# A change to a kernel

A Trainium2 kernel in Tile for eight cores. Each change is traced through the code before it is run; then its result is given, and at the end why.

## The inputs

From the reference program:

~~~python
D_MODEL = 1024
BATCH = 1
SEQ = 256
DEPTH = 2
N_A_LAYERS = DEPTH // 2
N_B_LAYERS = DEPTH - N_A_LAYERS
HGRN_EXPAND = 128
HGRN_HEADS = D_MODEL // HGRN_EXPAND
HGRN_DK = HGRN_EXPAND
HGRN_DV = D_MODEL // HGRN_HEADS
HGRN_D_KEY = HGRN_HEADS * HGRN_DK
HGRN_D_VAL = HGRN_HEADS * HGRN_DV
HGRN_CHUNK = 64
NSA_HEADS = 16
NSA_KV_HEADS = 4
NSA_GROUP = NSA_HEADS // NSA_KV_HEADS
NSA_HEAD_DIM = D_MODEL // NSA_HEADS
NSA_Q_WIDTH = NSA_HEADS * NSA_HEAD_DIM
N_BRANCH = 3
CMP_BLOCK = 32
CMP_STRIDE = 16
CMP_HIDDEN = 256
SEL_BLOCK = 64
N_SELECT = 16
WINDOW = 512
Q_BLOCK = 128
ROPE_THETA = 10000.0
FFN_HIDDEN = -(-8 * D_MODEL // (3 * 256)) * 256
EPS = 1e-6
NEG_INF = -1e30
FORCE_SCORE = 1e9
kernel_name = 'yoco_hgrn2_nsa_hybrid'
_drawn_inputs = setup_float32
def setup_float32(seed: int = 0) -> dict:
    key = jax.random.key(0)
    ks = jax.random.split(key, 24)
    D = D_MODEL
    def nrm(k, shape, scale):
        return jax.random.normal(k, shape, jnp.float32) * scale
    def gain(k, shape):
        return 1.0 + nrm(k, shape, 0.02)
    return {
        'x': nrm(ks[0], (BATCH, SEQ, D), 1.0),
        'c': nrm(ks[1], (BATCH, D), 1.0),
        'ada_w': nrm(ks[2], (2 * DEPTH, D, 3 * D), 0.5 * D ** -0.5),
        'ada_b': nrm(ks[3], (2 * DEPTH, 3 * D), 0.02),
        'norm_mix': gain(ks[4], (DEPTH, D)),
        'norm_ffn': gain(ks[5], (DEPTH, D)),
        'hgrn_w_in': nrm(ks[6], (N_A_LAYERS, D, 2 * HGRN_D_KEY + 2 * HGRN_D_VAL), D ** -0.5),
        'hgrn_lower_bounds': nrm(ks[7], (N_A_LAYERS, HGRN_D_KEY), 0.5),
        'hgrn_out_norm': gain(ks[8], (N_A_LAYERS, HGRN_DV)),
        'hgrn_w_out': nrm(ks[9], (N_A_LAYERS, HGRN_D_VAL, D), HGRN_D_VAL ** -0.5),
        'kv_ada_w': nrm(ks[10], (D, 2 * D), 0.5 * D ** -0.5),
        'kv_ada_b': nrm(ks[11], (2 * D,), 0.02),
        'kv_norm': gain(ks[12], (D,)),
        'nsa_w_kv': nrm(ks[13], (D, 2 * N_BRANCH * NSA_KV_HEADS * NSA_HEAD_DIM), D ** -0.5),
        'nsa_k_norm': gain(ks[14], (N_BRANCH, NSA_HEAD_DIM)),
        'cmp_pos': nrm(ks[15], (2, CMP_BLOCK, NSA_HEAD_DIM), 0.1),
        'cmp_w1': nrm(ks[16], (2, CMP_BLOCK * NSA_HEAD_DIM, CMP_HIDDEN), (CMP_BLOCK * NSA_HEAD_DIM) ** -0.5),
        'cmp_w2': nrm(ks[17], (2, CMP_HIDDEN, NSA_HEAD_DIM), CMP_HIDDEN ** -0.5),
        'nsa_w_q': nrm(ks[18], (N_B_LAYERS, D, NSA_Q_WIDTH + N_BRANCH * NSA_HEADS), D ** -0.5),
        'nsa_q_norm': gain(ks[19], (N_B_LAYERS, NSA_HEAD_DIM)),
        'nsa_w_out': nrm(ks[20], (N_B_LAYERS, NSA_Q_WIDTH, D), NSA_Q_WIDTH ** -0.5),
        'ffn_w_in': nrm(ks[21], (DEPTH, D, 2 * FFN_HIDDEN), D ** -0.5),
        'ffn_w_out': nrm(ks[22], (DEPTH, FFN_HIDDEN, D), FFN_HIDDEN ** -0.5),
    }
def setup_float32(seed=0):
    import zlib
    import numpy as np
    out = dict(_drawn_inputs(seed))
    spreads = {}
    factors = {'norm_mix': 8.0,
     'norm_ffn': 6.905,
     'hgrn_out_norm': 8.0,
     'kv_ada_b': 8.0,
     'kv_norm': 24.347,
     'nsa_k_norm': 23.483,
     'cmp_pos': 26.454,
     'nsa_q_norm': 23.612}
    for name, (base, spread) in spreads.items():
        noise = np.random.default_rng([zlib.crc32(name.encode()), seed]).standard_normal(out[name].shape)
        drawn = base * np.exp(spread * noise) if base else spread * noise
        out[name] = __import__('jax').numpy.asarray(drawn.astype(out[name].dtype))
    for name, factor in factors.items():
        out[name] = (out[name] * factor).astype(out[name].dtype)
    return out
def setup_inputs():
    return {k: jnp.asarray(v).astype(jnp.bfloat16) for k, v in setup_float32(0).items()}
~~~

## The kernel

This version passes the check below. Parts that the changes do not touch are left out, as marked.

~~~python
import numpy as np
from concourse import mybir
import concourse.bass as bass
F32 = mybir.dt.float32
F16 = mybir.dt.float16
BF = mybir.dt.bfloat16
AF = mybir.ActivationFunctionType
OP = mybir.AluOpType
AX = mybir.AxisListType
G8 = [list(range(8))]
EPS = 1e-6
NEG = -1e30
LE, SI = "natural_log_exp_and_others", "silu_and_others"
def input_shard_spec():
    c = ("core_a", "core_b", "hbm")
    return {
        "c": (None, c),
        "ada_w": (None, c, None),
        "kv_ada_w": (c, None),
        "hgrn_w_out": (None, None, c),
        "nsa_w_out": (None, None, c),
        "ffn_w_out": (None, c, None),
    }
def host_tables():
# ... lines 25 to 45 left out
    ident = np.eye(128, dtype=np.float32)
    bf = np.concatenate([lm.reshape(128, 384), cm.reshape(128, 64), tri, tri], axis=1).astype(ml_dtypes.bfloat16)
    f32 = np.concatenate([cos.reshape(128, 64), sin.reshape(128, 64), -sin.reshape(128, 64), valid], axis=1).astype(np.float32)
    return ident.astype(ml_dtypes.bfloat16), np.ascontiguousarray(bf), np.ascontiguousarray(f32)
def kernel(tc, ins, outs):
    nc = tc.nc
    E_ = mybir.EngineType
    tabs = [nc.inline_tensor(a, name=f"tab{i}") for i, a in enumerate(host_tables())]
    with tc.sbuf_pool(name="w", bufs=1) as wp, tc.sbuf_pool(name="s", bufs=1) as sp, tc.psum_pool(name="ps", bufs=1) as pp:
        with tc.manual_schedule(engines={E_.PE, E_.Activation, E_.DVE, E_.Pool, E_.SP}):
            spec = [("mr0", [128, 8, 16], F32), ("mr1", [128, 8, 32], F32), ("mr2", [128, 8, 32], F32), ("mr3", [128, 8, 32], F32)]
            spec += [(f"st{i}", [128, 8, 2], F32) for i in range(3)]
            spec += [(f"{n}{h}", [128, 8, 128], F16) for n in ("oG", "xG0", "rcv0", "xG1", "oH", "xG2", "rcv1") for h in "ab"]
            spec += [(f"outg{h}", [128, 8, 128], BF) for h in "ab"]
            dst = {n: sp.tile(shp, dt, name=n) for n, shp, dt in spec}
            with tc.collective(replica_groups=G8, shared_outs=[d[:] for d in dst.values()], sems=len(dst)) as cc:
                body(tc, nc, ins, outs, tabs, wp, sp, pp, cc, dst, dict(zip(dst, cc.sems)))
def body(tc, nc, ins, outs, tabs, wp, sp, pp, cc, dst, sems):
    V, S, PE, PO, SY = nc.vector, nc.scalar, nc.tensor, nc.gpsimd, nc.sync
    out = outs[0]
    def sb(shape, dt, name, tag=None):
        return sp.tile(shape, dt, name=name, tag=tag or name)
    def bank(i, shape, dt=F32):
        return pp.tile(shape, dt, name=f"bank{i}", tag=f"b{i}")
    def load(dst, src, after=None, eng=SY):
        i = eng.dma_start(out=dst, in_=src)
        if after is not None:
            tc.add_manual_dep(i.ins, after.ins.name, mybir.DependencyInfo(mybir.DependencyClass.Sync, mybir.DependencyReason.DATA), reason="load order")
        return i
# ... lines 75 to 77 left out
    ada2 = [wp.tile([128, 2, 3072], BF, name=f"ada{i}", tag=f"ada{i}") for i in range(2)]
# ... lines 79 to 91 left out
    hw = wp.tile([128, 8, 4, 128], BF, name="hw", tag="hw")
    hsrc = ins["hgrn_w_in"][0].rearrange("(k p) (q h c) -> p k q h c", p=128, q=4, h=8)
    def load_hw(q, k0, k1, after=None):
        load(hw[:, k0:k1, q], hsrc[:, k0:k1, q, bass.ds(pid, 1), :].rearrange("p k h c -> p k (h c)"), after=after)
# ... lines 96 to 106 left out
    A = sb([128, 3, 128], F16, "A")
# ... lines 108 to 111 left out
    PO.memset(pc[:], 0.0)
    vcz = sb([64, 128], F16, "vcz")
    PO.memset(vcz[:], 0.0)
    KKl = sb([128, 2, 288], F16, "KKl")
    PO.memset(KKl[:], 0.0)
    hcv = sb([128, 2, 64], F16, "hcv")
    PO.memset(hcv[:], 0.0)
    kcT = sb([128, 2, 16], F16, "kcT")
    PO.memset(kcT[:], 0.0)
    junk = [bank(7, [128, 512])]
    def W(n, c=512):
        for _ in range(n):
            PE.matmul(junk[0][:, 0:c], wsrc[:, 0:128], wsrc[:, 0:c], start=True, stop=True)
    def allgather(name, src, pat="R p f -> S p R f"):
        d = dst[name]
        n = cc.remote_dma_broadcast_einops(d[:], src[:], remote_sem=sems[name], repeat=pat)
        cc.wait_inc(sems[name], n, acquire=[d[:]])
        return d
    def gather2(name, src):
        return [allgather(name + "ab"[h], src[h]) for h in range(2)]
    def alltoall(name, src):
        d = dst[name]
        n = cc.remote_dma_broadcast_einops(d[:], src[:], remote_sem=sems[name], rearrange="R p S f -> S p R f")
        cc.wait_inc(sems[name], n, acquire=[d[:]])
        return d
# ... lines 137 to 149 left out
    def modpart(bk, cols):
        ps = bank(bk, [128, len(cols), 2])
        for i, (w, j) in enumerate(cols):
            PE.matmul(ps[:, i], w[:, j * 128:(j + 1) * 128], chl[:], start=True, stop=True)
        return ps
    ps0 = modpart(0, [(ada[0], j) for j in range(16)])
    mp0 = sb([128, 16], F32, "mp0")
    i_mp0 = V.tensor_reduce(mp0[:], ps0[:], axis=AX.X, op=OP.add)
    mr0 = allgather("mr0", mp0)
    PO.tensor_copy(id16[:], idb[:])
    W(3)
# ... lines 161 to 163 left out
    wkv = wp.tile([128, 8, 6, 64], BF, name="wkv")
    ksrc = ins["nsa_w_kv"].rearrange("(k p) (j h c) -> p k j h c", p=128, j=6, h=4)
    wq = wp.tile([128, 8, 128], BF, name="wq")
    wg48 = wp.tile([128, 8, 48], BF, name="wg48")
    def load_wkv(lo, hi, after=None):
        for s_, j in list(enumerate((2, 4, 0, 1, 3, 5)))[lo:hi]:
            load(wkv[:, :, s_], ksrc[:, :, j, bass.ds(pid // 2, 1), :].rearrange("p k h c -> p k (h c)"), after=after)
            after = None
    cw2 = wp.tile([128, 2, 2, 64], BF, name="cw2")
# ... lines 173 to 181 left out
    hwo = wp.tile([128, 8, 128], BF, name="hwo")
# ... lines 183 to 185 left out
    def load_fwi(l, ts=(0, 1), after=None):
        if len(fwi) == l:
            fwi.append(wp.tile([128, 8, 2, 352], BF, name=f"fwi{l}", tag="fwi0"))
        for t in ts:
            load(fwi[l][:, :, t], fsrc[l][:, :, t, bass.ds(pid, 1), :].rearrange("p k h m -> p k (h m)"), after=after)
    def load_fwo(l, after=None):
        wo = wp.tile([128, 3, 1024], BF, name=f"fwo{l}", tag="fwo0")
        load(wo[:, 0:2], ins["ffn_w_out"][l, 0:256].rearrange("(m p) d -> p m d", p=128), after=after)
        load(wo[0:96, 2], ins["ffn_w_out"][l, 256:352])
        fwo.append(wo)
    load_fwi(0)
    ss0 = sb([128, 2, 2], F32, "ss0")
    r0 = sb([128, 2], F32, "r0")
# ... lines 199 to 216 left out
    for k in range(8):
        for j in range(2):
            PE.matmul(psx[k // 2][:, k % 2, j * 128:(j + 1) * 128], xt[:, j, k * 128:(k + 1) * 128], dgx[:, j], start=True, stop=True)
    psv2 = bank(5, [128, 2, 128], BF)
    for j in range(2):
# ... lines 222 to 224 left out
    m0 = sb([128, 16], F32, "m0")
    V.tensor_reduce(m0[:], mr0[:].rearrange("p r c -> p c r"), axis=AX.X, op=OP.add)
    V.tensor_tensor(m0[:], m0[:], vT[:, 0:16], OP.add)
    gs0 = sb([128, 8], F32, "gs0")
# ... lines 229 to 236 left out
    def proj(bk, q):
        ps = bank(bk, [128, 256])
        for k in (0, 2, 1, 3, 4, 6, 5, 7):
            PE.matmul(ps[:], hw[:, k, q], hT[:, k], start=(k == 0), stop=(k == 7))
        return ps
    psf = proj(0, 1)
    psq = proj(6, 0)
# ... lines 244 to 258 left out
    N = Nx[:, 1:257]
    V.tensor_tensor_scan(N, ones2[:], spf[:], 0.0, OP.mult, OP.add)
    S.activation(cq[:], cq[:], AF.Exp, scale=-1.0)
    P = sb([128, 256], F32, "P")
# ... lines 263 to 267 left out
    X = sb([128, 8, 256], F16, "X", "D4")
    Dl = sb([128, 6, 256], F32, "Dl", "G6")
    spz = sb([128, 256], F32, "spz")
    def levels(eng, lo, hi):
        for l in range(lo, hi):
            b = (32, 16, 8, 4, 2, 1)[l]
            n = 128 // b
            gv = N.rearrange("p (n t b) -> p n t b", t=2, b=b)
            pv = P[:].rearrange("p (n t b) -> p n t b", t=2, b=b)
            dv = Dl[:, l].rearrange("p (n t b) -> p n t b", t=2, b=b)
            gm = gv[:, :, 0, b - 1:b].to_broadcast([128, n, b])
            eng.tensor_tensor(dv[:, :, 0], pv[:, :, 0], gm, OP.subtract)
            eng.tensor_tensor(dv[:, :, 1], gm, gv[:, :, 1], OP.subtract)
    def times_q(lo, hi):
        for l in range(lo, hi):
            b = 128 >> l
            xv = X[:, l].rearrange("p (n t b) -> p n t b", t=2, b=b)[:, :, 1]
            V.tensor_tensor(xv, xv, qb[:].rearrange("p (n t b) -> p n t b", t=2, b=b)[:, :, 1], OP.mult)
# ... lines 286 to 304 left out
    psD = bank(4, [128, 6, 2, 32])
    PE.matmul(psA[:, 0:128], X[:, 0, 0:128], X[:, 0, 128:256], start=True, stop=True)
    for j in range(2):
        PE.matmul(psA[0:64, 128 + j * 64:192 + j * 64], X[:, 1, j * 128:j * 128 + 64], X[:, 1, j * 128 + 64:j * 128 + 128], start=True, stop=True)
    W(3)
    for n in range(4):
        PE.matmul(psA[64 * (n % 2):64 * (n % 2) + 32, 256 + 32 * (n // 2):288 + 32 * (n // 2)], X[:, 2, n * 64:n * 64 + 32], X[:, 2, n * 64 + 32:n * 64 + 64], start=True, stop=True)
    for lv in (0, 1, 5, 2, 3, 4):
        for blk in range(8):
            j, i = blk // 4, blk % 4
            a, b = (X[:, 3 + lv], X[:, 3 + lv]) if lv < 5 else (kb[:], qb[:])
            PE.matmul(psD[32 * i:32 * i + 32, lv, j], a[:, blk * 32:blk * 32 + 32], b[:, blk * 32:blk * 32 + 32], start=True, stop=True)
    psm1 = modpart(2, [(ada[0], j) for j in range(16, 24)] + [(ada[1], j) for j in range(24)])
    vv = sb([128, 2, 128], F16, "vv")
# ... lines 319 to 330 left out
    with nc.allow_low_precision("sum of disjoint masked terms"):
        V.tensor_reduce(Ds[:].rearrange("p j t -> p (j t)"), Dm[:].rearrange("p l t -> p t l"), axis=AX.X, op=OP.add)
    for i in range(4):
        eng = V.tensor_copy if i % 2 else S.copy
        eng(A[32 * i:32 * i + 32, 0::2, 32 * i:32 * i + 32], Ds[32 * i:32 * i + 32])
    mp1 = sb([128, 32], F32, "mp1")
    i_mp1 = V.tensor_reduce(mp1[:], psm1[:], axis=AX.X, op=OP.add)
    mr1 = allgather("mr1", mp1)
    load_wkv(0, 1, i_mp1)
    S.activation(cg[:], cg[:], AF.Exp, scale=-1.0)
# ... lines 341 to 345 left out
    pso = bank(3, [128, 256])
    PE.matmul(pso[:, 0:128], vv[:, 0], A[:, 0], start=True, stop=True)
    PE.matmul(pso[:, 128:256], vv[:, 0], A[:, 1], start=True, stop=False)
    PE.matmul(pso[:, 128:256], vv[:, 1], A[:, 2], start=False, stop=True)
    sqo = sb([128, 256], BF, "sqo")
    og = sb([128, 256], F32, "og")
    rbo = sb([128, 256], F32, "rbo")
    oT = [sb([128, 128], F16, f"oT{h}") for h in range(2)]
    tk = [slice(0, 128), slice(128, 256)]
    psr = [bank((4, 6)[h], [128, 128]) for h in range(2)]
    for h in range(2):
        S.activation(sqo[:, tk[h]], pso[:, tk[h]], AF.Square)
        PE.matmul(psr[h][:], onesb, sqo[:, tk[h]], start=True, stop=True)
    V.tensor_tensor(og[:], pso[:], sgg[:], OP.mult)
    for h in range(2):
# ... lines 361 to 366 left out
    nwo = wp.tile([128, 8, 128], BF, name="nwo")
    nsrc = ins["nsa_w_out"][0].rearrange("(k p) c -> p k c", p=128)
    load(nwo[:, 0:4], nsrc[:, 0:4])
    md = sb([128, 112], F32, "md")
    V.tensor_reduce(md[:, 16:48], mr1[:].rearrange("p r c -> p c r"), axis=AX.X, op=OP.add)
    V.tensor_tensor(md[:, 16:48], md[:, 16:48], vT[:, 16:48], OP.add)
    gates = sb([128, 4], F32, "gates")
# ... lines 374 to 376 left out
    def scale_shift(i, sc, sh, gn):
        V.scalar_tensor_tensor(gsc[:, i], md[:, sc:sc + 8], 1.0, vT[:, gn:gn + 8], OP.add, OP.mult)
        V.tensor_copy(shc[:, i], md[:, sh:sh + 8])
# ... lines 380 to 382 left out
    def ffn_scaled(l, i, plan):
        if plan[0] is None:
            fws.append(wp.tile([128, 8, 704], F16, name=f"fws{l}", tag="ada0"))
        for k, eng in plan[1:]:
            src = fwi[l][:, k].rearrange("p t m -> p (t m)")
            if eng is S:
                S.activation(fws[l][:, k], src, AF.Copy, scale=gsc[:, i, k:k + 1])
            else:
                eng.tensor_scalar(fws[l][:, k], src, gsc[:, i, k:k + 1], None, OP.mult)
    fws = []
    ffn_scaled(0, 0, [None, (0, S), (1, V), (2, V), (3, V)])
    xh = [[sb([128, 128], F16, f"xh{i}{h}") for h in range(2)] for i in range(3)]
    toks = [slice(0, 128), slice(128, 256)]
    def new_x(ps, gi, xi, fill=None, between=None):
        gt = gates[:, gi:gi + 1]
        xg = []
        for h in range(2):
            if h == 1 and between is not None:
                between()
            V.scalar_tensor_tensor(xh[xi][h][:], ps[h][:], gt, xT[:, toks[h]] if xi == 0 else xh[xi - 1][h][:], OP.mult, OP.add)
            xg.append(allgather(f"xG{xi}" + "ab"[h], xh[xi][h]))
        sqh = sb([128, 256], BF, f"sqh{xi}", "sqh")
        pss = bank(6, [128, 2])
# ... lines 406 to 409 left out
        for h in range(2):
            PE.matmul(pss[:, h:h + 1], sqh[:, toks[h]], onesb[:, 0:1], start=True, stop=True)
        ssp = sb([128, 2], F32, f"ssp{xi}")
        i_s = S.copy(ssp[:], pss[:])
        st = allgather(f"st{xi}", ssp)
        if fill is not None:
            fill(1)
        return xg, st, (i_s if xi == 2 else i_)
    def rms(st, xi):
        r = sb([128, 2], F32, f"rx{xi}")
        V.tensor_reduce(r[:], st[:].rearrange("p r c -> p c r"), axis=AX.X, op=OP.add)
        S.activation(r[:], r[:], AF.Ln, scale=1.0 / 1024, bias=eps[:])
        S.activation(r[:], r[:], AF.Exp, scale=-0.5)
        return r
    def outproj(w, src, gi, xi, fill=None):
        ps = [bank((0, 1)[h], [128, 128]) for h in range(2)]
        for h in range(2):
            for k in range(8):
                PE.matmul(ps[h][:], w[:, k], src[h][:, k], start=(k == 0), stop=(k == 7))
        return new_x(ps, gi, xi, fill)
    bps = {}
    def ffn_bias(l, i, ms):
        if l not in bps:
            bps[l] = bank(2, [128, 3, 2, 64])
        for m in ms:
            M = 128 if m < 2 else 96
# ... lines 436 to 445 left out
    def fill0(part):
        if part == 0:
            ffn_scaled(0, 0, [1, (4, V), (5, V), (6, V), (7, V)])
            ffn_bias(0, 0, (0, 1))
            bc0.append(ffn_bias(0, 0, (2,)))
# ... lines 451 to 467 left out
    kvada = wp.tile([128, 2048], BF, name="kvada")
# ... lines 469 to 472 left out
    def ffn(l, xg, st, i, bc, mid):
# ... lines 474 to 482 left out
        for h in range(2):
            for m in range(3):
                M = 128 if m < 2 else 96
                ps = bank(3 * h + m, [128, 2, 128])
                for t in range(2):
                    for k in range(8):
                        PE.matmul(ps[0:M, t], fws[l][:, k, t * 352 + m * 128:t * 352 + m * 128 + M], xg[h][:, k], start=(k == 0), stop=(k == 7))
                pab[h, m] = ps
                if h == 0 and m == 2:
                    PE.matmul(prb[:], onesb, dg[:].rearrange("p a b -> p (a b)"), start=True, stop=True)
                    S.copy(rb[:], prb[:])
        for h in range(2):
            def last(m, M):
                V.scalar_tensor_tensor(u[h][0:M, m], t2s[m][0:M], bc[0:M, m, 1:2], t1s[m][0:M], OP.add, OP.mult)
            t1s, t2s = [], []
            for m in range(3):
                M = 128 if m < 2 else 96
# ... lines 500 to 512 left out
        for h in range(2):
            pay = sb([128, 8, 128], F16, f"pay{l}{h}", f"F{h}")
            pss = [bank(b_, [128, 4, 128]) for b_ in ((0, 1), (2, 3))[h]]
            for g in range(2):
                for c in range(4):
                    for m in range(2):
                        PE.matmul(pss[g][:, c], fwo[l][:, m, (4 * g + c) * 128:(4 * g + c + 1) * 128], u[h][:, m], start=(c == 0 and m == 0), stop=False)
            for g in range(2):
                for c in range(4):
                    PE.matmul(pss[g][:, c], fwo[l][0:96, 2, (4 * g + c) * 128:(4 * g + c + 1) * 128], u[h][0:96, 2], start=False, stop=(c == 3))
                eng = V.tensor_copy if g else S.copy
                i_ = eng(pay[:, 4 * g:4 * g + 4], pss[g][:])
# ... lines 525 to 530 left out
    for v, n in ((0, 2), (2, 1), (3, 1)):
        g = gq[:] if v < 2 else gk[:, v - 1]
        shp = [128, 2, n, 32]
        for h in range(2):
            sl, ot = slice(32 * h, 32 * h + 32), slice(32 - 32 * h, 64 - 32 * h)
            for o_, tt, gs in ((rc, t_cos, sl), (rs, t_nsin if h == 0 else t_sin, ot)):
                PO.tensor_tensor(o_[:, :, v:v + n, sl], tt.unsqueeze(2).to_broadcast(shp), g[:, gs].unsqueeze(1).unsqueeze(1).to_broadcast(shp), OP.mult)
    gkq = sb([16, 64], F32, "gkq")
    PO.tensor_tensor(gkq[:], gk[0:16, 0], gq[0:16], OP.mult)
    def mid0():
        psv3 = bank(6, [128, 64], BF)
        PE.transpose(psv3[:, 0:56], vec2[:], idb[0:56, 0:56])
        S.copy(vT[:, 128:184], psv3[:, 0:56])
        for a in range(2):
            PO.tensor_copy(vb[:, a], vT[:, (48, 128)[a]:(48, 128)[a] + 16])
            PO.tensor_copy(vg[:, a], vT[:, (104, 144)[a]:(104, 144)[a] + 8])
        PO.tensor_copy(posb[:].rearrange("p a b -> p (a b)"), vT[:, 152:184])
# ... lines 548 to 550 left out
    rcv = ffn(0, xg0, st0, 0, bc0[0], mid0)
    ps = modpart(6, [(ada[2], j) for j in range(16)] + [(kvada[:], j) for j in range(16)])
    W(1)
    S.preload_act_table_set(LE)
    mp2 = sb([128, 32], F32, "mp2")
    i_mp2 = V.tensor_reduce(mp2[:], ps[:], axis=AX.X, op=OP.add)
    mr2 = allgather("mr2", mp2)
    load(wg48[:], ins["nsa_w_q"][0].rearrange("(k p) c -> p k c", p=128)[:, :, 1024:1072], after=i_mp2)
    for a in range(2):
        PO.tensor_copy(KKl[:].rearrange("p v (n s) -> p v n s", s=16)[:, :, 17 * a, 0::2], posb[:, :, 8 * a:8 * a + 8])
    wS = wp.tile([128, 8, 512], F16, name="wS", tag="hw")
    wgS = wp.tile([128, 8, 6], F16, name="wgS")
# ... lines 563 to 568 left out
    md2 = sb([128, 2, 16], F32, "md2")
    xg, st1, i_x2 = new_x(ps2, 1, 1, None, lambda: V.tensor_reduce(md2[:].rearrange("p a b -> p (a b)"), mr2[:].rearrange("p r c -> p c r"), axis=AX.X, op=OP.add))
    V.tensor_tensor(md2[:], md2[:], vb[:], OP.add)
    V.scalar_tensor_tensor(gsc[:, 1:3], md2[:, :, 8:16], 1.0, vg[:], OP.add, OP.mult)
    V.tensor_copy(shc[:, 1:3], md2[:, :, 0:8])
    cw1 = wp.tile([128, 2, 16, 256], BF, name="cw1")
    load_wkv(5, 6, i_x2)
    after = None
    for v in range(2):
        load(cw1[:, v], ins["cmp_w1"][v].rearrange("(j p) h -> p j h", p=128), after=after)
        after = None
# ... lines 580 to 582 left out
    load(ada2[1][:, 1], ins["ada_w"][3])
    load_fwi(1, (0,))
    brow = sb([128, 518], F32, "brow")
    for k in range(8):
# ... lines 587 to 593 left out
    wg = wp.tile([128, 8, 3, 2], BF, name="wg")
# ... lines 595 to 598 left out
    for k in range(6):
        PO.tensor_scalar(wS[:, k, 384:512], wkv[:, k, 4:6].rearrange("p a b -> p (a b)"), gsc[:, 2, k:k + 1], None, OP.mult)
    psb = bank(1, [128, 256])
    def bias_mm(o, i, w):
        for k in range(8):
            PE.matmul(o, shc[:, i, k:k + 1].to_broadcast([128, 128]), w(k), start=(k == 0), stop=(k == 7))
    bias_mm(psb[:, 0:128], 1, lambda k: wq[:, k])
    bias_mm(psb[:, 128:256], 2, lambda k: wkv[:, k, 0:2].rearrange("p a b -> p (a b)"))
    S.copy(brow[:, 0:256], psb[:])
    pst = [bank((4, 2)[j], [128, 256]) for j in range(2)]
    r1 = rms(st1, 1)
    for k in range(8):
        src = wkv[:, k, 2:4].rearrange("p a b -> p (a b)")
        if k == 7:
            continue
        if k > 4:
            S.activation(wS[:, k, 256:384], src, AF.Copy, scale=gsc[:, 2, k:k + 1])
        else:
            V.tensor_scalar(wS[:, k, 256:384], src, gsc[:, 2, k:k + 1], None, OP.mult)
    for j in range(2):
        for k in range(8):
            PE.matmul(pst[j][:], xg[j][:, k], wS[:, k, 0:256], start=(k == 0), stop=(k == 7))
    PT = sb([128, 2, 4, 64], F16, "PT", "G6")
    KV = sb([128, 2, 2, 64], F16, "KV")
    vw = sb([128, 2, 2, 64], F16, "vw")
    gl = sb([128, 2, 6], F32, "gl")
    sqk = sb([128, 2, 4, 64], F32, "sqk", "F4")
    rn = sb([128, 2, 4], F32, "rn")
    rn16 = sb([128, 2, 4], F16, "rn16")
    pn = sb([128, 2, 4, 64], F16, "pn")
    ra = sb([128, 2, 4, 64], F16, "ra")
    rbb = sb([128, 2, 4, 64], F16, "rbb")
    qr = sb([128, 2, 2, 64], F16, "qr")
    kr = sb([128, 2, 2, 2, 64], F16, "kr")
    f2 = lambda a: a.rearrange("p v d -> p (v d)")
    def pt_qk(j):
        V.scalar_tensor_tensor(f2(PT[:, j]), pst[j][:, 0:256], r1[:, j:j + 1], brow[:, 0:256], OP.mult, OP.add)
        S.activation(f2(sqk[:, j]), f2(PT[:, j]), AF.Square)
    psB = bank(6, [128, 3, 134])
    pvv = []
    def proj_b():
        bias_mm(psB[:, 2, 0:128], 2, lambda k: wkv[:, k, 2:4].rearrange("p a b -> p (a b)"))
        bias_mm(psB[:, 2, 128:134], 1, lambda k: wg[:, k].rearrange("p a b -> p (a b)"))
        for j in range(2):
            for k in range(8):
                PE.matmul(psB[:, j, 0:128], xg[j][:, k], wS[:, k, 256:384], start=(k == 0), stop=(k == 7))
            for k in range(8):
                PE.matmul(psB[:, j, 128:134], xg[j][:, k], wgS[:, k], start=(k == 0), stop=(k == 7))
    def pt_kv():
        for j in range(2):
            V.scalar_tensor_tensor(f2(KV[:, j]), psB[:, j, 0:128], r1[:, j:j + 1], brow[:, 256:384], OP.mult, OP.add)
    def pt_g():
        for j in range(2):
            V.scalar_tensor_tensor(gl[:, j], psB[:, j, 128:134], r1[:, j:j + 1], brow[:, 384:390], OP.mult, OP.add)
        PO.tensor_scalar(ge[:].rearrange("p j b h -> p j (b h)"), gl[:], -1.0, 40.0, OP.mult, OP.min)
        S.activation(ge[:], ge[:], AF.Exp)
        PO.tensor_scalar(ge[:], ge[:], 1.0, None, OP.add)
    def proj_v(part):
        if part == 2:
            pvv.append(bank(5, [128, 3, 128]))
            bias_mm(pvv[0][:, 2], 2, lambda k: wkv[:, k, 4:6].rearrange("p a b -> p (a b)"))
        else:
            for k in range(8):
                PE.matmul(pvv[0][:, part], xg[part][:, k], wS[:, k, 384:512], start=(k == 0), stop=(k == 7))
    def pt_vw():
        ps = pvv[0]
        for j in range(2):
            V.scalar_tensor_tensor(f2(vw[:, j]), ps[:, j], r1[:, j:j + 1], brow[:, 390:518], OP.mult, OP.add)
    def red(j):
        V.tensor_reduce(rn[:, j], sqk[:, j], axis=AX.X, op=OP.add)
    def ln_exp(j):
        S.activation(rn[:, j], rn[:, j], AF.Ln, scale=1.0 / 64, bias=eps[:])
        S.activation(rn16[:, j], rn[:, j], AF.Exp, scale=-0.5)
    def p_n(j):
        V.tensor_tensor(pn[:, j], PT[:, j], rn16[:, j].unsqueeze(2).to_broadcast([128, 4, 64]), OP.mult)
    def rope(j, step):
        dup = lambda a: a.unsqueeze(2).to_broadcast([128, 2, 2, 64])
        if step == 0:
            (PO if j else V).tensor_tensor(ra[:, j], pn[:, j], rc[:, j], OP.mult)
        elif step == 1:
            V.tensor_tensor(rbb[:, j, :, 0:32], pn[:, j, :, 32:64], rs[:, j, :, 0:32], OP.mult)
        elif step == 2:
            V.tensor_tensor(rbb[:, j, :, 32:64], pn[:, j, :, 0:32], rs[:, j, :, 32:64], OP.mult)
        elif step == 3:
            V.tensor_tensor(qr[:, j], ra[:, j, 0:2], rbb[:, j, 0:2], OP.add)
        else:
            V.tensor_tensor(kr[:, j], dup(ra[:, j, 2:4]), dup(rbb[:, j, 2:4]), OP.add)
    ptc = [bank((3, 4)[v], [128, 256], F16) for v in range(2)]
    ptr = [bank(1, [128, 4, 128], F16)]
    qkT = [sb([128, 4, 128], F16, f"qkT{j}") for j in range(2)]
    def tr_c(j):
        for v in range(2):
            for l in range(2):
                PE.transpose(ptc[v][64 * l:64 * l + 64, j * 128:(j + 1) * 128], KV[:, j, v], id16[:])
    def tr_qk(j):
        if j:
            ptr.append(bank(7, [128, 4, 128], F16))
        PE.transpose(ptr[j][:, 3], f2(pn[:, j, 0:2]), id16[:])
        if j == 0:
            proj_v(2)
        PE.transpose(ptr[j][:, 0], f2(qr[:, j]), id16[:])
        for b in range(2):
            PE.transpose(ptr[j][:, 1 + b], kr[:, j, b].rearrange("p a b -> p (a b)"), id16[:])
    mx = sb([128, 2, 2, 2], F32, "mx")
    nmx = sb([128, 2, 2, 2], F32, "nmx")
    den = sb([128, 2, 2, 2], F32, "den")
    p0 = sb([128, 2, 2, 128], F16, "p0")
    p1 = sb([128, 2, 2, 256], F16, "p1")
    psS = {}
    def scores(j, hs_=(0, 1)):
        n = 128 * (j + 1)
        for h in hs_:
            ps = bank((0, 1, 2, 4)[2 * j + h], [128, 2, n])
            psS[j, h] = ps
            hs = slice(64 * h, 64 * h + 64)
            for b in range(2):
                for jk in range(j + 1):
                    PE.matmul(ps[:, b, jk * 128:(jk + 1) * 128], qkT[j][hs, 0], qkT[jk][hs, 1 + b], start=(b == 0 and jk == 0), stop=False)
            PE.matmul(ps[:, :, j * 128:(j + 1) * 128], idb[:], t_tri2, start=False, stop=True)
    def maxes(j, h, b=slice(0, 2), fill=lambda: None):
        V.tensor_reduce(mx[:, j, h, b], psS[j, h][:, b], axis=AX.X, op=OP.max)
        fill()
        V.tensor_scalar(nmx[:, j, h, b], mx[:, j, h, b], -0.125, None, OP.mult)
    def exps(j, hs_=(0, 1), bs=(0, 1)):
        for h in hs_:
            for b in bs:
                S.activation((p0, p1)[j][:, h, b], psS[j, h][:, b], AF.Exp, scale=0.125, bias=nmx[:, j, h, b:b + 1], accum_out=den[:, j, h, b:b + 1])
    def compress(psc, v):
        kv_ = KKl[:, v].rearrange("p (n s) -> p n s", s=16)
        for a in range(2):
            for j in range(16):
                rhs, o = (kv_[:, 0:16, 2 * j], psc[:, v, a, 0:16]) if j < 8 else (kv_[:, 2:18, 2 * j - 16], psc[:, v, a, 1:17])
                PE.matmul(o, cw1[:, v, j, a * 128:(a + 1) * 128], rhs, start=False, stop=(v == 1 and a == 1 and j == 15))
    ge = sb([128, 2, 3, 2], F32, "ge")
    proj_b()
    pt_qk(0)
    for k in range(6, 8):
        S.activation(wS[:, k, 384:512], wkv[:, k, 4:6].rearrange("p a b -> p (a b)"), AF.Copy, scale=gsc[:, 2, k:k + 1])
    red(0)
    ln_exp(0)
    pt_qk(1)
    p_n(0)
    red(1)
    ln_exp(1)
    for step in range(5):
        rope(0, step)
    tr_qk(0)
    S.copy(brow[:, 256:390], psB[:, 2])
    S.copy(brow[:, 390:518], pvv[0][:, 2])
    S.copy(qkT[0][:], ptr[0][:])
    pt_kv()
    W(1)
    tr_c(0)
    tr_c(1)
    p_n(1)
    rope(1, 0)
    for v, cp in ((0, S.copy), (1, V.tensor_copy)):
        cp(KKl[0:64, v, 16:272], ptc[v][0:64])
        cp(KKl[64:128, v, 16:271], ptc[v][64:128, 1:256])
    scores(0)
    pt_g()
    maxes(0, 0, fill=lambda: rope(1, 1))
    exps(0, (0,))
    rope(1, 2)
    maxes(0, 1, fill=lambda: rope(1, 3))
    rope(1, 4)
    psc = bank(3, [128, 2, 2, 17])
    PE.matmul(psc[:].rearrange("p v a c -> p (v a c)"), id16[:], pc[:].rearrange("p a b c -> p (a b c)")[:, 0:68], start=True, stop=False)
    compress(psc, 0)
    compress(psc, 1)
    tr_qk(1)
    exps(0, (1,))
    S.copy(qkT[1][:], ptr[1][:])
    proj_v(0)
    scores(1)
    gval = sb([128, 2, 2], F32, "gval")
    posh = sb([128, 4], F32, "posh")
    zc = sb([128, 4, 15], F32, "zc")
    ec = sb([128, 4, 15], F32, "ec")
    hc = sb([128, 2, 15], F16, "hc")
    coef = sb([128, 2, 2, 2], F32, "coef")
    dgc = sb([128, 8, 128], F16, "dgc")
    pT0 = sb([128, 2, 2, 128], F16, "pT0")
    pT1 = [sb([128, 2, 2, 128], F16, f"pT1{h}") for h in range(2)]
    def weigh(j, h, b, eng):
        eng.tensor_scalar(dgc[:, 4 * j + 2 * h + b], id16[:], coef[:, j, b, h:h + 1], None, OP.mult)
    psc4 = psc[:].rearrange("p v a c -> p (v a) c")
    V.tensor_reduce(posh[:], psc4[:, :, 0::16], axis=AX.X, op=OP.add)
    V.tensor_tensor(zc[:], psc4[:, :, 1:16], posh[:].unsqueeze(2).to_broadcast([128, 4, 15]), OP.add)
    V.tensor_scalar(ec[:], zc[:], -1.0, 40.0, OP.mult, OP.min)
    V.tensor_tensor(coef[:, 0], ge[:, 0, 1:3], den[:, 0].rearrange("p h b -> p b h"), OP.mult)
    V.reciprocal(gval[:], ge[:, :, 0])
    V.reciprocal(coef[:, 0], coef[:, 0])
    for h in range(2):
        for b in range(2):
            weigh(0, h, b, PO)
    PO.tensor_tensor(gval[:], gval[:], t_valid.unsqueeze(2).to_broadcast([128, 2, 2]), OP.mult)
    S.activation(ec[:], ec[:], AF.Exp)
    S.activation(ec[:], ec[:], AF.Ln, bias=1.0)
    S.activation(ec[:], ec[:], AF.Exp, scale=-1.0)
    maxes(1, 0, slice(0, 1), lambda: V.tensor_tensor(hc[:], zc[:, 0:2], ec[:, 0:2], OP.mult))
    exps(1, (0,), (0,))
    dup = lambda a: a.unsqueeze(2).to_broadcast([128, 2, 2, 15])
    V.tensor_tensor(hcv[:].rearrange("p a (d c) -> p a d c", d=2)[:, :, :, 0:15], dup(zc[:, 2:4]), dup(ec[:, 2:4]), OP.mult)
    maxes(1, 0, slice(1, 2))
    psc2 = bank(3, [128, 128])
    for a in range(2):
        PE.matmul(psc2[0:15, 0:64], hc[:, a], cw2[:, 0, a], start=(a == 0), stop=(a == 1))
    for a in range(2):
        PE.matmul(psc2[0:64, 64:128], hcv[:, a], cw2[:, 1, a], start=(a == 0), stop=(a == 1))
    ps = modpart(7, [(ada[2], j) for j in range(16, 24)] + [(ada[3], j) for j in range(24)])
    junk[0] = bank(7, [128, 512])
    kss = sb([16, 1], F32, "kss")
    kcj = sb([16, 64], F32, "kcj")
    kdg = sb([16, 16], F16, "kdg")
    kc = sb([16, 2, 64], F16, "kc")
    S.activation(kcj[0:15], psc2[0:15, 0:64], AF.Square, accum_out=kss[0:15])
    S.activation(kss[0:15], kss[0:15], AF.Ln, scale=1.0 / 64, bias=eps[0:15])
    S.activation(kss[0:15], kss[0:15], AF.Exp, scale=-0.5)
    S.activation(kdg[0:15, 0:15], id16[0:15, 0:15], AF.Copy, scale=kss[0:15])
    d2 = lambda a: a.unsqueeze(1).to_broadcast([15, 2, 64])
    V.tensor_tensor(kc[0:15], d2(psc2[0:15, 0:64]), d2(gkq[0:15]), OP.mult)
    exps(1, (0,), (1,))
    pb0 = bank(0, [128, 2, 2, 128])
    for h in range(2):
        for b in range(2):
            PE.matmul(pb0[:, h, b], p0[:, h, b], dgc[:, 2 * h + b], start=True, stop=True)
    pkc = bank(6, [128, 16])
    PE.matmul(pkc[:, 0:15], kc[0:15].rearrange("p a b -> p (a b)"), kdg[0:15, 0:15], start=True, stop=True)
    mp3 = sb([128, 32], F32, "mp3")
    i_mp3 = V.tensor_reduce(mp3[:], ps[:], axis=AX.X, op=OP.add)
    mr3 = allgather("mr3", mp3)
    load_fwi(1, (1,), i_mp3)
    maxes(1, 1)
    exps(1, (1,))
    V.tensor_copy(vcz[0:15, 0:64], psc2[0:15, 64:128])
    V.tensor_copy(vcz[32:47, 64:128], psc2[32:47, 64:128])
    def coef1(h, rec):
        if rec:
            V.reciprocal(coef[:, 1, :, h], coef[:, 1, :, h])
        else:
            V.tensor_tensor(coef[:, 1, :, h], ge[:, 1, 1:3, h], den[:, 1, h], OP.mult)
    coef1(0, False)
    coef1(0, True)
    PO.tensor_tensor(md4[:], mr3[:, 0:4], mr3[:, 4:8], OP.add)
    PO.tensor_tensor(md4[:, 0:2], md4[:, 0:2], md4[:, 2:4], OP.add)
    PO.tensor_tensor(md4[:, 0], md4[:, 0], vT[:, 64:96], OP.add)
    PO.tensor_tensor(md[:, 64:96], md4[:, 0], md4[:, 1], OP.add)
    PO.tensor_tensor(gsc[:, 3], md[:, 80:88], vT[:, 120:128], OP.mult)
    PO.tensor_tensor(gsc[:, 3], gsc[:, 3], vT[:, 120:128], OP.add)
    PO.tensor_copy(shc[:, 3], md[:, 72:80])
    PO.tensor_copy(gates[:, 2:3], md[:, bass.ds(ppid + 64, 1)])
    PO.tensor_copy(gates[:, 3:4], md[:, bass.ds(ppid + 88, 1)])
    for h in range(2):
        V.tensor_copy(kcT[64 * h:64 * h + 64, h, 0:15], pkc[64 * h:64 * h + 64, 0:15])
    weigh(1, 0, 0, V)
    weigh(1, 0, 1, V)
    psC = bank(3, [128, 64])
    PE.matmul(psC[:], idb[:], t_cm, start=True, stop=False)
    for j in range(2):
        PE.matmul(psC[:, 32 * j:32 * j + 32], qkT[j][:, 3], kcT[:].rearrange("p a b -> p (a b)"), start=False, stop=(j == 1))
    proj_v(1)
    sc_ = sb([128, 4, 16], F32, "sc_")
    cmx = sb([128, 4], F32, "cmx")
    psC4 = psC[:].rearrange("p (a b) -> p a b", a=4)
    V.tensor_reduce(cmx[:], psC4, axis=AX.X, op=OP.max)
    coef1(1, False)
    V.tensor_tensor(sc_[:], psC4, cmx[:].unsqueeze(2).to_broadcast([128, 4, 16]), OP.subtract)
    coef1(1, True)
    S.activation(sc_[:], sc_[:], AF.Exp, scale=0.125)
    weigh(1, 1, 0, V)
    weigh(1, 1, 1, V)
    cden = sb([128, 2, 2], F32, "cden")
    V.tensor_reduce(cden[:].rearrange("p j h -> p (j h)"), sc_[:], axis=AX.X, op=OP.add)
    scg = sb([128, 4, 16], F32, "scg")
    V.tensor_tensor(scg[:], sc_[:], gval[:].rearrange("p j h -> p (j h)").unsqueeze(2).to_broadcast([128, 4, 16]), OP.mult)
    V.reciprocal(cden[:], cden[:])
    V.tensor_tensor(pc[:, :, :, 0:16], scg[:].rearrange("p (j h) c -> p j h c", j=2), cden[:].unsqueeze(3).to_broadcast([128, 2, 2, 16]), OP.mult)
    pt_vw()
    S.copy(pT0[:], pb0[:])
    pb1 = [bank((1, 2)[h], [128, 2, 2, 128]) for h in range(2)]
    def pb1_(h):
        for b in range(2):
            for jk in range(2):
                PE.matmul(pb1[h][:, b, jk], p1[:, h, b, jk * 128:(jk + 1) * 128], dgc[:, 4 + 2 * h + b], start=True, stop=True)
    pb1_(0)
    pb1_(1)
    S.copy(pT1[0][:], pb1[0][:])
    pTc = sb([64, 2, 128], F16, "pTc")
    pbc = bank(3, [128, 2, 128], F16)
    for j in range(2):
        PE.transpose(pbc[0:64, j], pc[:, j].rearrange("p a b -> p (a b)"), id16[:])
    S.copy(pTc[:], pbc[0:64])
    V.tensor_copy(pT1[1][:], pb1[1][:])
    psoo = [bank((0, 4)[j], [128, 128]) for j in range(2)]
    oT2 = [sb([128, 128], F16, f"oU{j}") for j in range(2)]
    for j in range(2):
        for h in range(2):
            for b in range(2):
                for jk in range(j + 1):
                    PE.matmul(psoo[j][64 * h:64 * h + 64], vw[:, jk, b], pT0[:, h, b] if j == 0 else pT1[h][:, b, jk], start=(b == 0 and jk == 0), stop=False)
        PE.matmul(psoo[j][:], vcz[:], pTc[:, j], start=False, stop=True)
        S.copy(oT2[j][:], psoo[j][:])
    oG2 = gather2("oH", oT2)
    ffn_scaled(1, 3, [None] + [(k, S if k == 3 else PO if k == 7 else V) for k in range(8)])
    ffn_bias(1, 3, (0,))
    bc1 = []
    def fill1(part):
        if part == 0:
            bc1.append(ffn_bias(1, 3, (1, 2)))
    xg, st2, i_x3 = outproj(nwo, oG2, 2, 2, fill1)
    load_fwo(1, i_x3)
    dgt = sb([128, 128], F16, "dgt")
    V.tensor_scalar(dgt[:], id16[:], gates[:, 3:4], None, OP.mult)
    rcv = ffn(1, xg, st2, 3, bc1[0], None)
    pf = [bank(4 + j, [128, 128]) for j in range(2)]
    W(3)
    for j in range(2):
        PE.matmul(pf[j][:], xh[2][j][:], id16[:], start=True, stop=False)
        for k in range(8):
            PE.matmul(pf[j][:], rcv[j][:, k], dgt[:], start=False, stop=(k == 7))
        fin = sb([128, 128], BF, f"fin{j}")
        V.tensor_copy(fin[:], pf[j][:])
        og_ = allgather("outg" + "ab"[j], fin)
        SY.dma_start(out=out[0, j * 128:(j + 1) * 128], in_=og_[:].rearrange("p r c -> p (r c)"))
~~~

## The check

Each version is built for the chip and then run in the instruction-level simulator with its race detector on. The run must end, and the outputs must be finite and agree with the reference within bounds. A version can fail by a data race, a semaphore race, a deadlock, NaN or inf, wrong values, a read of memory that it has not written, or a refusal by the build. The simulator fills memory that was never written with NaN and refuses most reads of bytes that still belong to an earlier tile. Tile gives a tile its slot at its first write; tiles of one tag take their slots in the order in which the code first writes them, while other ready work may be reordered; a deadlock over slots is found when the kernel is built.

## Change 1, to the kernel above

~~~diff
--- before.py
+++ after.py
@@ -796,18 +796,16 @@
     S.activation(ec[:], ec[:], AF.Exp)
     S.activation(ec[:], ec[:], AF.Ln, bias=1.0)
     S.activation(ec[:], ec[:], AF.Exp, scale=-1.0)
-    maxes(1, 0, slice(0, 1), lambda: V.tensor_tensor(hc[:], zc[:, 0:2], ec[:, 0:2], OP.mult))
-    exps(1, (0,), (0,))
+    V.tensor_tensor(hc[:], zc[:, 0:2], ec[:, 0:2], OP.mult)
     dup = lambda a: a.unsqueeze(2).to_broadcast([128, 2, 2, 15])
     V.tensor_tensor(hcv[:].rearrange("p a (d c) -> p a d c", d=2)[:, :, :, 0:15], dup(zc[:, 2:4]), dup(ec[:, 2:4]), OP.mult)
-    maxes(1, 0, slice(1, 2))
+    maxes(1, 0)
     psc2 = bank(3, [128, 128])
     for a in range(2):
         PE.matmul(psc2[0:15, 0:64], hc[:, a], cw2[:, 0, a], start=(a == 0), stop=(a == 1))
     for a in range(2):
         PE.matmul(psc2[0:64, 64:128], hcv[:, a], cw2[:, 1, a], start=(a == 0), stop=(a == 1))
     ps = modpart(7, [(ada[2], j) for j in range(16, 24)] + [(ada[3], j) for j in range(24)])
-    junk[0] = bank(7, [128, 512])
     kss = sb([16, 1], F32, "kss")
     kcj = sb([16, 64], F32, "kcj")
     kdg = sb([16, 16], F16, "kdg")
@@ -818,21 +816,21 @@
     S.activation(kdg[0:15, 0:15], id16[0:15, 0:15], AF.Copy, scale=kss[0:15])
     d2 = lambda a: a.unsqueeze(1).to_broadcast([15, 2, 64])
     V.tensor_tensor(kc[0:15], d2(psc2[0:15, 0:64]), d2(gkq[0:15]), OP.mult)
-    exps(1, (0,), (1,))
+    exps(1, (0,))
+    pkc = bank(6, [128, 16])
+    PE.matmul(pkc[:, 0:15], kc[0:15].rearrange("p a b -> p (a b)"), kdg[0:15, 0:15], start=True, stop=True)
+    maxes(1, 1)
+    mp3 = sb([128, 32], F32, "mp3")
+    i_mp3 = V.tensor_reduce(mp3[:], ps[:], axis=AX.X, op=OP.add)
+    mr3 = allgather("mr3", mp3)
+    load_fwi(1, (1,), i_mp3)
+    for h in range(2):
+        V.tensor_copy(kcT[64 * h:64 * h + 64, h, 0:15], pkc[64 * h:64 * h + 64, 0:15])
+    exps(1, (1,), (0,))
     pb0 = bank(0, [128, 2, 2, 128])
     for h in range(2):
         for b in range(2):
             PE.matmul(pb0[:, h, b], p0[:, h, b], dgc[:, 2 * h + b], start=True, stop=True)
-    pkc = bank(6, [128, 16])
-    PE.matmul(pkc[:, 0:15], kc[0:15].rearrange("p a b -> p (a b)"), kdg[0:15, 0:15], start=True, stop=True)
-    mp3 = sb([128, 32], F32, "mp3")
-    i_mp3 = V.tensor_reduce(mp3[:], ps[:], axis=AX.X, op=OP.add)
-    mr3 = allgather("mr3", mp3)
-    load_fwi(1, (1,), i_mp3)
-    maxes(1, 1)
-    exps(1, (1,))
-    V.tensor_copy(vcz[0:15, 0:64], psc2[0:15, 64:128])
-    V.tensor_copy(vcz[32:47, 64:128], psc2[32:47, 64:128])
     def coef1(h, rec):
         if rec:
             V.reciprocal(coef[:, 1, :, h], coef[:, 1, :, h])
@@ -849,11 +847,9 @@
     PO.tensor_copy(shc[:, 3], md[:, 72:80])
     PO.tensor_copy(gates[:, 2:3], md[:, bass.ds(ppid + 64, 1)])
     PO.tensor_copy(gates[:, 3:4], md[:, bass.ds(ppid + 88, 1)])
-    for h in range(2):
-        V.tensor_copy(kcT[64 * h:64 * h + 64, h, 0:15], pkc[64 * h:64 * h + 64, 0:15])
     weigh(1, 0, 0, V)
     weigh(1, 0, 1, V)
-    psC = bank(3, [128, 64])
+    psC = bank(7, [128, 64])
     PE.matmul(psC[:], idb[:], t_cm, start=True, stop=False)
     for j in range(2):
         PE.matmul(psC[:, 32 * j:32 * j + 32], qkT[j][:, 3], kcT[:].rearrange("p a b -> p (a b)"), start=False, stop=(j == 1))
@@ -862,18 +858,21 @@
     cmx = sb([128, 4], F32, "cmx")
     psC4 = psC[:].rearrange("p (a b) -> p a b", a=4)
     V.tensor_reduce(cmx[:], psC4, axis=AX.X, op=OP.max)
-    coef1(1, False)
     V.tensor_tensor(sc_[:], psC4, cmx[:].unsqueeze(2).to_broadcast([128, 4, 16]), OP.subtract)
-    coef1(1, True)
     S.activation(sc_[:], sc_[:], AF.Exp, scale=0.125)
-    weigh(1, 1, 0, V)
-    weigh(1, 1, 1, V)
+    exps(1, (1,), (1,))
+    V.tensor_copy(vcz[0:15, 0:64], psc2[0:15, 64:128])
+    V.tensor_copy(vcz[32:47, 64:128], psc2[32:47, 64:128])
     cden = sb([128, 2, 2], F32, "cden")
     V.tensor_reduce(cden[:].rearrange("p j h -> p (j h)"), sc_[:], axis=AX.X, op=OP.add)
+    coef1(1, False)
     scg = sb([128, 4, 16], F32, "scg")
     V.tensor_tensor(scg[:], sc_[:], gval[:].rearrange("p j h -> p (j h)").unsqueeze(2).to_broadcast([128, 4, 16]), OP.mult)
     V.reciprocal(cden[:], cden[:])
+    coef1(1, True)
     V.tensor_tensor(pc[:, :, :, 0:16], scg[:].rearrange("p (j h) c -> p j h c", j=2), cden[:].unsqueeze(3).to_broadcast([128, 2, 2, 16]), OP.mult)
+    weigh(1, 1, 0, V)
+    weigh(1, 1, 1, V)
     pt_vw()
     S.copy(pT0[:], pb0[:])
     pb1 = [bank((1, 2)[h], [128, 2, 2, 128]) for h in range(2)]
@@ -883,6 +882,7 @@
                 PE.matmul(pb1[h][:, b, jk], p1[:, h, b, jk * 128:(jk + 1) * 128], dgc[:, 4 + 2 * h + b], start=True, stop=True)
     pb1_(0)
     pb1_(1)
+    junk[0] = bank(7, [128, 512])
     S.copy(pT1[0][:], pb1[0][:])
     pTc = sb([64, 2, 128], F16, "pTc")
     pbc = bank(3, [128, 2, 128], F16)
~~~

### Trace

1. The hunks in order.
 - Hunk 1: `maxes(1, 0, slice(0, 1), ...)`, its half `exps` and `maxes(1, 0, slice(1, 2))` become a bare `hc` product and one `maxes(1, 0)` (`psS[1,0]` in bank 2, `mx`, `nmx`). `junk[0] = bank(7, ...)` leaves its place.
 - Hunk 2: `exps(1, (0,))` does both b. `pkc` (bank 6), `maxes(1, 1)`, `mp3`/`mr3`/`load_fwi` and the `kcT` copies move before `pb0` (bank 0). `exps(1, (1,))` is split. The `vcz` copies leave.
 - Hunk 3: the old `kcT` copies go, and `psC` moves from bank 3 to bank 7.
 - Hunk 4: `exps(1, (1,), (1,))`, `vcz`, `coef1(1, ...)` and `weigh(1, 1, ...)` land around the softmax over `sc_`.
 - Hunk 5: `junk[0]` is created after `pb1_(1)`.

2. Maxes. With the default `b=slice(0, 2)`, `mx[:, 1, 0, b]` is [128,2] and `psS[1, 0][:, b]` is [128,2,256]; the reduce over X gives [128,2]. `fill` defaults to an empty lambda, so no work is lost: the `hc` product now stands alone. Its `ec` comes from three Scalar activations above it, and `hc` precedes the `psc2` matmuls. The shapes match.

3. Are all (h, b) exponentials still made, each before its reader? The calls are h=0 b=0,1; h=1 b=0; h=1 b=1. `coef1(0, False)` reads `den[:, 1, 0]` after the first call. `coef1(1, False)` reads `den[:, 1, 1]`, and the line `exps(1, (1,), (1,))` is above it. `pb1_(1)` reads `p1[:, 1]` and `dgc` 6 and 7, written by the two `weigh(1, 1, ...)` lines above. Both biases `nmx[:, 1, 1, b]` come from `maxes(1, 1)` before the first split call. Four of four are covered.

4. Bank 7. Its sequence is `ptr[1]`, `ps` (modpart), `psC`, new junk. `ptr[1]` is emptied by `S.copy(qkT[1][:], ptr[1][:])` before modpart. `ps` is read by `i_mp3`, which precedes `psC`. Does a `W` run on the old junk tile between modpart and the new line? The code between is printed in full: `weigh`, `proj_v` and matmuls, but no `W(`. The old junk's last use is `W(1)` before `tr_c(0)`, ahead of `ptr[1]`. Tag order agrees with write order.

5. `psC` accumulation there: the identity matmul has `start=True` over all 64 columns on 128 partitions; then j=0 covers columns 0:32 and j=1 covers 32:64 with `start=False`. By the Trainium skill's PSUM page the first clears the bank's bits and sets them for those columns, so the later ones add. No second group is open in bank 7, since each `modpart` matmul has `start=True, stop=True`.

6. Bank 3: `psc`, `psc2`, `pbc`. `psc2` now lives longer, because the `vcz` copies follow the `sc_` subtraction. `pbc` is first written after them in the text, so it waits for those Vector copies. Does any of those copies wait for `pbc`? They need only `psc2`, finished much earlier. `vcz` itself is read at `psoo`, later still.

7. Deadlock walk.
 - PE: psc2, modpart, pkc, pb0, psC, proj_v(1), pb1, pbc.
 - Vector: maxes(1,0), kc, maxes(1,1), mp3, kcT, coef1(0), weigh(1,0), cmx, subtract, vcz, cden, coef1(1).
 - Scalar: kss chain, kdg, exps h0, exps h1 b0, Exp of `sc_`, exps h1 b1, copy of pT0.
 
 `kcT` on Vector waits for `pkc`, which waits for `kc` and `kdg`; both are earlier than anything waiting on `kcT`. `psC` waits for `kcT` and `mp3`. `cden` waits for Exp, which waits for the subtraction. Every edge runs forward in the text. On Pool, `weigh(0, ...)` and `gval` precede the `mr3` consumers, so `pb0` and `scg` need nothing from the remote cores.

8. Remaining banks. Bank 0: `pb0` follows `exps(0, (0,))`. Bank 6: `pkc` follows the readers of `psB` (`brow`, `pt_kv`, `pt_g`). Bank 2: `pb1[1]` waits for `exps(1, (0,))`. Bank 4: `psoo[1]` waits for the last split `exps`, which now lies later but still above it. No bank is taken before its readers.

9. The collective: `mr3` has one broadcast and one wait as before, with payload `mp3` written just above. `load_fwi(1, (1,), i_mp3)` follows the definition of `i_mp3`; `fwi[1]` exists from `load_fwi(1, (0,))`. `kcT` column 15 keeps its memset zero. Every moved instruction keeps its engine and operands, so none becomes illegal; no buffer grows.

10. Weighing: `ffn` and `ffn_bias` are partly unseen, but their layer-1 calls run after the new junk tile is defined, as earlier. The riskiest new access is `psC` in bank 7, closed by `V.tensor_reduce(mp3[:], ps[:], ...)` ahead of it and by the absence of any `W` in between. No fault was found; the forecast is that the version passes with the same values.

Verdict before the run: it passes the check (chance of passing: 94 in 100).

### Result

The version passed the check.

## Why change 1 passed

A near version deadlocked:

~~~text
concourse.bass_interp.DeadlockException: Deadlock detected!
Tile bank3_1452 (needed by I-1453, InstMatmult from kernel.py::854) is waiting for a slot of tag 'b3' of pool 'ps' (bufs=1); all of that tag's slots are held by bank3_1372.
If the tiles on a line above must be live at the same time, raise bufs= for their tag or give some of them another tag.
Core 0, ins I-1454, InstMatmult from kernel.py::856 deadlocked waiting for instruction I-1453, InstMatmult from kernel.py::854 to start in instruction I-1454
Core 0, ins I-1455, InstMatmult from kernel.py::856 deadlocked waiting for instruction I-1453, InstMatmult from kernel.py::854 to start in instruction I-1455
[cut]
~~~

From that version to this one:

~~~diff
--- before.py
+++ after.py
@@ -807,5 +807,4 @@
         PE.matmul(psc2[0:64, 64:128], hcv[:, a], cw2[:, 1, a], start=(a == 0), stop=(a == 1))
     ps = modpart(7, [(ada[2], j) for j in range(16, 24)] + [(ada[3], j) for j in range(24)])
-    junk[0] = bank(7, [128, 512])
     kss = sb([16, 1], F32, "kss")
     kcj = sb([16, 64], F32, "kcj")
@@ -851,5 +850,5 @@
     weigh(1, 0, 0, V)
     weigh(1, 0, 1, V)
-    psC = bank(3, [128, 64])
+    psC = bank(7, [128, 64])
     PE.matmul(psC[:], idb[:], t_cm, start=True, stop=False)
     for j in range(2):
@@ -884,4 +883,5 @@
     pb1_(0)
     pb1_(1)
+    junk[0] = bank(7, [128, 512])
     S.copy(pT1[0][:], pb1[0][:])
     pTc = sb([64, 2, 128], F16, "pTc")
~~~

The place most easily broken is the late move of the two `vcz` copies. They are the last readers of `psc2` (tag `b3`), and on Vector they now follow `V.tensor_reduce(cmx[:], psC4, ...)` and the `sc_` subtraction, both of which read `psC`. The line that keeps this right is `psC = bank(7, [128, 64])`: the slot of `psC` then waits only for the reader of `ps` (the `mp3` reduce), which stands earlier on Vector.

The near version kept `psC = bank(3, [128, 64])`. Its message has `bank3_1452` waiting for tag `b3` (bufs=1) at I-1453, with I-1454 and I-1455 behind it. One matmul followed by two from one source line fits the identity `PE.matmul(psC[:], idb[:], t_cm, ...)` and the `j` loop. The holder `bank3_1372` is `psc2`, the tile of tag `b3` that the code writes just before `psC`. The cycle is `psC` on the `vcz` copies, those on `cmx` by Vector's order, and `cmx` on `psC`.

The rule, from the message and Tile's slot behaviour: a one-slot tag passes on only after the old tile's last reader, so that reader must not queue behind a reader of the new tile.

The earlier passing kernel also had `psC` in bank 3; there the `vcz` copies stood before it. The `junk[0]` move is not decisive from the printed lines: no `W(` lies between its two places, and a slot is taken at first write. That split alone was not run.

On a chip. No chip run of this version is shown, and a pass in the simulator leaves that open.

The trace in hindsight. The forecast was right. Step 7 decided it: the Vector list puts `cmx` and the subtraction before `vcz`, and "`psC` waits for `kcT` and `mp3`" shows that `psC` does not need `vcz`. Step 4 gives the bank 7 order behind that. Step 6 asked only whether the late copies wait for `pbc`; it did not say that `psC` in bank 3 would have closed a cycle. Step 10 rested the layer-1 calls of the left-out `ffn` and `ffn_bias` on their place after the new junk tile. The pass settles the doubts on slots, at the build, and those on values in the simulator only.

To carry over. When a change delays the last reader of a one-slot PSUM tile, check that no earlier instruction on that reader's engine needs the next tile of the same tag.
